# Placement of the tile-2 PE partial-sum merge in the vector row loop, and pacing of the pool engine's side chain

A Trainium2 kernel in raw Bass, reviewed for correctness before it was run.

## The reference

~~~python
import jax, jax.numpy as jnp
from jax import lax
import numpy as np
D_MODEL = 1024
BATCH = 1
SEQ = 512
DEPTH = 1
N_META = 16
D_MIX = D_MODEL
D_SC = D_MIX // 2
D_CF = D_MIX - D_SC
N_GROUPS_SC = 8
N_GROUPS_CF = 8
SC_WIDTH = 3
CF_WIDTH = 31
D_IN = 3 * D_SC + 2 * D_CF
PEER_HEADS = 8
PEER_N_KEYS = 128
PEER_N_EXPERTS = PEER_N_KEYS * PEER_N_KEYS
PEER_D_KEY = 256
PEER_D_HALF = PEER_D_KEY // 2
PEER_TOPK = 16
PEER_CHUNK = 256
EPS = 1e-6
def rms_norm(x, g):
    xf = x.astype(jnp.float32)
    y = xf * lax.rsqrt(jnp.mean(xf * xf, axis=-1, keepdims=True) + EPS)
    return (y * g.astype(jnp.float32)).astype(x.dtype)
def layer_norm(x, g, b):
    xf = x.astype(jnp.float32)
    mu = jnp.mean(xf, axis=-1, keepdims=True)
    var = jnp.mean(jnp.square(xf - mu), axis=-1, keepdims=True)
    y = (xf - mu) * lax.rsqrt(var + EPS)
    return (y * g.astype(jnp.float32) + b.astype(jnp.float32)).astype(x.dtype)
def causal_depthwise_conv(x, w):
    k, c = w.shape
    return lax.conv_general_dilated(
        x, w[:, None, :].astype(x.dtype), window_strides=(1,), padding=[(k - 1, 0)],
        dimension_numbers=("NWC", "WIO", "NWC"), feature_group_count=c)
def short_conv_mixer(xv, bg, cg, w_conv):
    return bg * causal_depthwise_conv(cg * xv, w_conv)
def conformer_conv_mixer(a, gate, w_dw, b_dw, ln_g, ln_b):
    u = a * jax.nn.sigmoid(gate)
    u = causal_depthwise_conv(u, w_dw) + b_dw
    return jax.nn.silu(layer_norm(u, ln_g, ln_b))
def peer_route(q, sub_keys):
    s1 = jnp.einsum("thd,hnd->thn", q[..., :PEER_D_HALF], sub_keys[:, 0])
    s2 = jnp.einsum("thd,hnd->thn", q[..., PEER_D_HALF:], sub_keys[:, 1])
    v1, i1 = lax.top_k(s1, PEER_TOPK)
    v2, i2 = lax.top_k(s2, PEER_TOPK)
    cand = (v1[..., :, None] + v2[..., None, :]).reshape(q.shape[:-1] + (PEER_TOPK * PEER_TOPK,))
    vals, pos = lax.top_k(cand, PEER_TOPK)
    e1 = jnp.take_along_axis(i1, pos // PEER_TOPK, axis=-1)
    e2 = jnp.take_along_axis(i2, pos % PEER_TOPK, axis=-1)
    idx = e1 * PEER_N_KEYS + e2
    gates = jax.nn.softmax(vals.astype(jnp.float32), axis=-1).astype(q.dtype)
    return idx, gates
def peer_experts(xc, idx, gates, u, v):
    u_sel = jnp.take(u, idx, axis=0)
    act = jax.nn.gelu(jnp.einsum("chkd,cd->chk", u_sel, xc))
    v_sel = jnp.take(v, idx, axis=0)
    return jnp.einsum("chk,chkd->cd", act * gates, v_sel)
def peer_layer(x, w_q, sub_keys, u, v):
    b, t, d = x.shape
    n_tok = b * t
    pad = (-n_tok) % PEER_CHUNK
    xf = jnp.pad(x.reshape(n_tok, d), ((0, pad), (0, 0)))
    q = (xf @ w_q).reshape(n_tok + pad, PEER_HEADS, PEER_D_KEY)
    idx, gates = peer_route(q, sub_keys)
    n_chunks = (n_tok + pad) // PEER_CHUNK
    xc = xf.reshape(n_chunks, PEER_CHUNK, d)
    idxc = idx.reshape(n_chunks, PEER_CHUNK, PEER_HEADS, PEER_TOPK)
    gc = gates.reshape(n_chunks, PEER_CHUNK, PEER_HEADS, PEER_TOPK)
    out = lax.map(lambda args: peer_experts(args[0], args[1], args[2], u, v), (xc, idxc, gc))
    return out.reshape(n_tok + pad, d)[:n_tok].reshape(b, t, d)
def first_inputs(seed: int = 0) -> dict:
    key = jax.random.key(seed)
    ks = jax.random.split(key, 20)
    f32 = jnp.float32
    nrm = lambda k, shape, s: (jax.random.normal(k, shape, f32) * s)
    gain = lambda k, shape: 1.0 + 0.02 * jax.random.normal(k, shape, f32)
    return {
        "x": nrm(ks[0], (BATCH, SEQ, D_MODEL), 1.0),
        "meta_tokens": nrm(ks[1], (N_META, D_MODEL), 1.0),
        "norm_mix_g": gain(ks[2], (DEPTH, D_MODEL)),
        "w_in": nrm(ks[3], (DEPTH, D_MODEL, D_IN), D_MODEL ** -0.5),
        "sc_conv_w": nrm(ks[4], (DEPTH, SC_WIDTH, D_SC), SC_WIDTH ** -0.5),
        "cf_conv_w": nrm(ks[5], (DEPTH, CF_WIDTH, D_CF), CF_WIDTH ** -0.5),
        "cf_conv_b": nrm(ks[6], (DEPTH, D_CF), 0.02),
        "cf_ln_g": gain(ks[7], (DEPTH, D_CF)),
        "cf_ln_b": nrm(ks[8], (DEPTH, D_CF), 0.02),
        "out_norm_g_sc": gain(ks[9], (DEPTH, D_SC)),
        "out_norm_g_cf": gain(ks[10], (DEPTH, D_CF)),
        "w_out": nrm(ks[11], (DEPTH, D_MIX, D_MODEL), D_MIX ** -0.5),
        "norm_ffn_g": gain(ks[12], (DEPTH, D_MODEL)),
        "peer_w_q": nrm(ks[13], (DEPTH, D_MODEL, PEER_HEADS * PEER_D_KEY), D_MODEL ** -0.5),
        "peer_sub_keys": nrm(ks[14], (DEPTH, PEER_HEADS, 2, PEER_N_KEYS, PEER_D_HALF), PEER_D_HALF ** -0.5),
        "peer_u": nrm(ks[15], (DEPTH, PEER_N_EXPERTS, D_MODEL), D_MODEL ** -0.5),
        "peer_v": nrm(ks[16], (DEPTH, PEER_N_EXPERTS, D_MODEL), PEER_HEADS ** -0.5),
        "final_norm_g": gain(ks[17], (D_MODEL,)),
    }
def first_block(x, meta_tokens, norm_mix_g, w_in, sc_conv_w, cf_conv_w, cf_conv_b, cf_ln_g, cf_ln_b,
              out_norm_g_sc, out_norm_g_cf, w_out, norm_ffn_g, peer_w_q, peer_sub_keys, peer_u, peer_v,
              final_norm_g):
    b = x.shape[0]
    meta = jnp.broadcast_to(meta_tokens[None].astype(x.dtype), (b, N_META, x.shape[-1]))
    h = jnp.concatenate([meta, x], axis=1)
    splits = [D_SC, 2 * D_SC, 3 * D_SC, 3 * D_SC + D_CF]
    for l in range(DEPTH):
        hn = rms_norm(h, norm_mix_g[l])
        proj = hn @ w_in[l]
        xv, bg, cg, ga, gg = jnp.split(proj, splits, axis=-1)
        y_sc = short_conv_mixer(xv, bg, cg, sc_conv_w[l])
        y_cf = conformer_conv_mixer(ga, gg, cf_conv_w[l], cf_conv_b[l], cf_ln_g[l], cf_ln_b[l])
        y = jnp.concatenate([rms_norm(y_sc, out_norm_g_sc[l]), rms_norm(y_cf, out_norm_g_cf[l])], axis=-1)
        h = h + y @ w_out[l]
        hn = rms_norm(h, norm_ffn_g[l])
        h = h + peer_layer(hn, peer_w_q[l], peer_sub_keys[l], peer_u[l], peer_v[l])
    h = rms_norm(h, final_norm_g)
    return h[:, N_META:]
FFN_HIDDEN = 2816
FFN_RESIDUAL_WEIGHT = 0.5
MLA_HEADS = 8
MLA_NOPE_DIM = 64
MLA_ROPE_DIM = 32
MLA_V_DIM = 64
Q_LORA_RANK = 192
KV_LORA_RANK = 128
ROPE_THETA = 10000.0
MAX_POS_OFFSET = 1024
FOX_HEADS = 8
FOX_HEAD_DIM = 64
FOX_WIDTH = FOX_HEADS * FOX_HEAD_DIM
FOX_BF_MIN = 1.0
FOX_BF_MAX = 6.0
MLA_WIDTH = MLA_HEADS * MLA_V_DIM
Q_BLOCK = 128
RMS_EPS = 1e-6
IN_SPLIT_SIZES = (Q_LORA_RANK, KV_LORA_RANK, MLA_ROPE_DIM,
                  FOX_WIDTH, FOX_WIDTH, FOX_WIDTH, FOX_HEADS,
                  D_MODEL, D_MODEL)
IN_WIDTH = sum(IN_SPLIT_SIZES)
def rms_norm_2(x, gain):
    xf = x.astype(jnp.float32)
    y = xf * lax.rsqrt(jnp.mean(xf * xf, axis=-1, keepdims=True) + RMS_EPS)
    return (y * gain.astype(jnp.float32)).astype(x.dtype)
def swiglu(x, w_gate, w_up, w_down):
    return (jax.nn.silu(x @ w_gate) * (x @ w_up)) @ w_down
def rope_tables(positions):
    half = MLA_ROPE_DIM // 2
    inv_freq = ROPE_THETA ** (-jnp.arange(half, dtype=jnp.float32) / half)
    ang = positions.astype(jnp.float32)[..., None] * inv_freq
    return jnp.cos(ang), jnp.sin(ang)
def apply_rotary(x, cos, sin):
    half = x.shape[-1] // 2
    xf = x.astype(jnp.float32)
    x1, x2 = xf[..., :half], xf[..., half:]
    return jnp.concatenate([x1 * cos - x2 * sin, x2 * cos + x1 * sin], axis=-1).astype(x.dtype)
def to_heads(t):
    return t.transpose(0, 2, 1, 3)
def from_heads(t):
    b, h, s, d = t.shape
    return t.transpose(0, 2, 1, 3).reshape(b, s, h * d)
def blocked_causal_attention(q, k, v, log_decay_cum=None):
    b, h, s, dk = q.shape
    dv = v.shape[-1]
    n_blocks = s // Q_BLOCK
    scale = dk ** -0.5
    k_pos = jnp.arange(s)
    def one_block(i):
        start = i * Q_BLOCK
        q_blk = lax.dynamic_slice_in_dim(q, start, Q_BLOCK, axis=2)
        logits = jnp.einsum('bhqd,bhkd->bhqk', q_blk, k,
                            preferred_element_type=jnp.float32) * scale
        if log_decay_cum is not None:
            c_q = lax.dynamic_slice_in_dim(log_decay_cum, start, Q_BLOCK, axis=2)
            logits = logits + (c_q[..., :, None] - log_decay_cum[..., None, :])
        q_pos = start + jnp.arange(Q_BLOCK)
        logits = jnp.where(k_pos[None, :] <= q_pos[:, None], logits, -jnp.inf)
        probs = jax.nn.softmax(logits, axis=-1)
        return jnp.einsum('bhqk,bhkd->bhqd', probs.astype(v.dtype), v)
    out = lax.map(one_block, jnp.arange(n_blocks))
    return out.transpose(1, 2, 0, 3, 4).reshape(b, h, s, dv)
def mla_mixer(q_lat, kv_lat, k_rope, cos, sin, q_lat_norm, w_qb, kv_lat_norm, w_kvb,
              q_nope_gain, q_rope_gain, k_nope_gain, k_rope_gain):
    b, s, _ = q_lat.shape
    q = (rms_norm_2(q_lat, q_lat_norm) @ w_qb).reshape(b, s, MLA_HEADS, MLA_NOPE_DIM + MLA_ROPE_DIM)
    q_nope = rms_norm_2(q[..., :MLA_NOPE_DIM], q_nope_gain)
    q_rope = apply_rotary(rms_norm_2(q[..., MLA_NOPE_DIM:], q_rope_gain),
                          cos[:, :, None, :], sin[:, :, None, :])
    kv = (rms_norm_2(kv_lat, kv_lat_norm) @ w_kvb).reshape(b, s, MLA_HEADS, MLA_NOPE_DIM + MLA_V_DIM)
    k_nope = rms_norm_2(kv[..., :MLA_NOPE_DIM], k_nope_gain)
    v = kv[..., MLA_NOPE_DIM:]
    k_r = apply_rotary(rms_norm_2(k_rope, k_rope_gain), cos, sin)
    k_r = jnp.broadcast_to(k_r[:, :, None, :], (b, s, MLA_HEADS, MLA_ROPE_DIM))
    q_full = jnp.concatenate([q_nope, q_rope], axis=-1)
    k_full = jnp.concatenate([k_nope, k_r], axis=-1)
    out = blocked_causal_attention(to_heads(q_full), to_heads(k_full), to_heads(v))
    return from_heads(out)
def fox_mixer(fq, fk, fv, f_logit, q_gain, k_gain, b_f):
    b, s, _ = fq.shape
    q = rms_norm_2(fq.reshape(b, s, FOX_HEADS, FOX_HEAD_DIM), q_gain)
    k = rms_norm_2(fk.reshape(b, s, FOX_HEADS, FOX_HEAD_DIM), k_gain)
    v = fv.reshape(b, s, FOX_HEADS, FOX_HEAD_DIM)
    log_f = jax.nn.log_sigmoid((f_logit + b_f).astype(jnp.float32))
    c = jnp.cumsum(log_f, axis=1).transpose(0, 2, 1)
    out = blocked_causal_attention(to_heads(q), to_heads(k), to_heads(v), c)
    return from_heads(out)
def second_inputs(seed: int = 0) -> dict:
    key = jax.random.key(seed)
    ks = iter(jax.random.split(key, 40))
    f32 = jnp.float32
    def w(shape, fan_in):
        return jax.random.normal(next(ks), (DEPTH,) + shape, f32) * (fan_in ** -0.5)
    def gain(*shape):
        return 1.0 + 0.02 * jax.random.normal(next(ks), (DEPTH,) + shape, f32)
    x = jax.random.normal(next(ks), (BATCH, SEQ, D_MODEL), f32)
    offsets = jax.random.randint(next(ks), (BATCH, 1), 0, MAX_POS_OFFSET, dtype=jnp.int32)
    positions = (offsets + jnp.arange(SEQ, dtype=jnp.int32)[None, :]).astype(jnp.int32)
    return {
        "x": x,
        "positions": positions,
        "ffn1_norm": gain(D_MODEL),
        "ffn1_w_gate": w((D_MODEL, FFN_HIDDEN), D_MODEL),
        "ffn1_w_up": w((D_MODEL, FFN_HIDDEN), D_MODEL),
        "ffn1_w_down": w((FFN_HIDDEN, D_MODEL), FFN_HIDDEN),
        "mix_norm": gain(D_MODEL),
        "w_in": w((D_MODEL, IN_WIDTH), D_MODEL),
        "mla_q_lat_norm": gain(Q_LORA_RANK),
        "mla_w_qb": w((Q_LORA_RANK, MLA_HEADS * (MLA_NOPE_DIM + MLA_ROPE_DIM)), Q_LORA_RANK),
        "mla_kv_lat_norm": gain(KV_LORA_RANK),
        "mla_w_kvb": w((KV_LORA_RANK, MLA_HEADS * (MLA_NOPE_DIM + MLA_V_DIM)), KV_LORA_RANK),
        "mla_q_nope_gain": gain(MLA_NOPE_DIM),
        "mla_q_rope_gain": gain(MLA_ROPE_DIM),
        "mla_k_nope_gain": gain(MLA_NOPE_DIM),
        "mla_k_rope_gain": gain(MLA_ROPE_DIM),
        "fox_q_gain": gain(FOX_HEAD_DIM),
        "fox_k_gain": gain(FOX_HEAD_DIM),
        "fox_b_f": jax.random.uniform(next(ks), (DEPTH, FOX_HEADS), f32, FOX_BF_MIN, FOX_BF_MAX),
        "w_branch_mla": w((MLA_WIDTH, D_MODEL), MLA_WIDTH),
        "w_branch_fox": w((FOX_WIDTH, D_MODEL), FOX_WIDTH),
        "b_gate": 0.02 * jax.random.normal(next(ks), (DEPTH, 2, D_MODEL), f32),
        "w_o": w((D_MODEL, D_MODEL), D_MODEL),
        "ffn2_norm": gain(D_MODEL),
        "ffn2_w_gate": w((D_MODEL, FFN_HIDDEN), D_MODEL),
        "ffn2_w_up": w((D_MODEL, FFN_HIDDEN), D_MODEL),
        "ffn2_w_down": w((FFN_HIDDEN, D_MODEL), FFN_HIDDEN),
    }
def second_block(x, positions, ffn1_norm, ffn1_w_gate, ffn1_w_up, ffn1_w_down, mix_norm, w_in,
              mla_q_lat_norm, mla_w_qb, mla_kv_lat_norm, mla_w_kvb, mla_q_nope_gain,
              mla_q_rope_gain, mla_k_nope_gain, mla_k_rope_gain, fox_q_gain, fox_k_gain,
              fox_b_f, w_branch_mla, w_branch_fox, b_gate, w_o, ffn2_norm, ffn2_w_gate,
              ffn2_w_up, ffn2_w_down):
    split_points = [int(p) for p in np.cumsum(IN_SPLIT_SIZES)[:-1]]
    cos, sin = rope_tables(positions)
    for l in range(DEPTH):
        x = x + FFN_RESIDUAL_WEIGHT * swiglu(rms_norm_2(x, ffn1_norm[l]),
                                             ffn1_w_gate[l], ffn1_w_up[l], ffn1_w_down[l])
        h = rms_norm_2(x, mix_norm[l])
        proj = h @ w_in[l]
        (q_lat, kv_lat, k_rope, fq, fk, fv, f_logit,
         g_mla, g_fox) = jnp.split(proj, split_points, axis=-1)
        y_mla = mla_mixer(q_lat, kv_lat, k_rope, cos, sin, mla_q_lat_norm[l], mla_w_qb[l],
                          mla_kv_lat_norm[l], mla_w_kvb[l], mla_q_nope_gain[l],
                          mla_q_rope_gain[l], mla_k_nope_gain[l], mla_k_rope_gain[l])
        y_fox = fox_mixer(fq, fk, fv, f_logit, fox_q_gain[l], fox_k_gain[l], fox_b_f[l])
        mixed = (jax.nn.sigmoid(g_mla + b_gate[l, 0]) * (y_mla @ w_branch_mla[l])
                 + jax.nn.sigmoid(g_fox + b_gate[l, 1]) * (y_fox @ w_branch_fox[l]))
        x = x + mixed @ w_o[l]
        x = x + FFN_RESIDUAL_WEIGHT * swiglu(rms_norm_2(x, ffn2_norm[l]),
                                             ffn2_w_gate[l], ffn2_w_up[l], ffn2_w_down[l])
    return x
def setup_inputs(seed=0):
    out = dict(first_inputs(seed))
    for name, value in second_inputs(seed + 1).items():
        if name != "x":
            out[name + "_2"] = value
    return out
def reference(
    x, meta_tokens, norm_mix_g, w_in, sc_conv_w, cf_conv_w, cf_conv_b, cf_ln_g, cf_ln_b,
    out_norm_g_sc, out_norm_g_cf, w_out, norm_ffn_g, peer_w_q, peer_sub_keys, peer_u, peer_v,
    final_norm_g, positions_2, ffn1_norm_2, ffn1_w_gate_2, ffn1_w_up_2, ffn1_w_down_2,
    mix_norm_2, w_in_2, mla_q_lat_norm_2, mla_w_qb_2, mla_kv_lat_norm_2, mla_w_kvb_2,
    mla_q_nope_gain_2, mla_q_rope_gain_2, mla_k_nope_gain_2, mla_k_rope_gain_2, fox_q_gain_2,
    fox_k_gain_2, fox_b_f_2, w_branch_mla_2, w_branch_fox_2, b_gate_2, w_o_2, ffn2_norm_2,
    ffn2_w_gate_2, ffn2_w_up_2, ffn2_w_down_2,
):
    x = first_block(
        x, meta_tokens, norm_mix_g, w_in, sc_conv_w, cf_conv_w, cf_conv_b, cf_ln_g, cf_ln_b,
        out_norm_g_sc, out_norm_g_cf, w_out, norm_ffn_g, peer_w_q, peer_sub_keys, peer_u,
        peer_v, final_norm_g,
    )
    return second_block(
        x, positions_2, ffn1_norm_2, ffn1_w_gate_2, ffn1_w_up_2, ffn1_w_down_2, mix_norm_2,
        w_in_2, mla_q_lat_norm_2, mla_w_qb_2, mla_kv_lat_norm_2, mla_w_kvb_2, mla_q_nope_gain_2,
        mla_q_rope_gain_2, mla_k_nope_gain_2, mla_k_rope_gain_2, fox_q_gain_2, fox_k_gain_2,
        fox_b_f_2, w_branch_mla_2, w_branch_fox_2, b_gate_2, w_o_2, ffn2_norm_2, ffn2_w_gate_2,
        ffn2_w_up_2, ffn2_w_down_2,
    )
_drawn_inputs = setup_inputs
def setup_inputs(seed=0):
    import zlib
    import numpy as np
    out = dict(_drawn_inputs(seed))
    spreads = {}
    factors = {'cf_ln_b': 2.936,
     'out_norm_g_sc': 3.05,
     'out_norm_g_cf': 2.974,
     'norm_ffn_g': 2.762,
     'ffn1_norm_2': 6.613,
     'mix_norm_2': 8.0,
     'mla_q_lat_norm_2': 8.0,
     'mla_kv_lat_norm_2': 8.0,
     'mla_q_nope_gain_2': 8.0,
     'mla_q_rope_gain_2': 8.0,
     'mla_k_nope_gain_2': 8.0,
     'mla_k_rope_gain_2': 8.0,
     'fox_q_gain_2': 8.0,
     'fox_k_gain_2': 8.0,
     'b_gate_2': 38.303,
     'ffn2_norm_2': 19.834}
    for name, (base, spread) in spreads.items():
        noise = np.random.default_rng([zlib.crc32(name.encode()), seed]).standard_normal(out[name].shape)
        drawn = base * np.exp(spread * noise) if base else spread * noise
        out[name] = __import__('jax').numpy.asarray(drawn.astype(out[name].dtype))
    for name, factor in factors.items():
        out[name] = (out[name] * factor).astype(out[name].dtype)
    return out
~~~

## The kernel before

This version passed the check below.

Parts that the change does not touch are left out, as marked.

~~~python
from contextlib import ExitStack
import numpy as np
import concourse.bass as bass
from concourse import mybir
P = 128
F = mybir.dt.float32
U = mybir.dt.uint32
I32 = mybir.dt.int32
R = mybir.dt.float32r
BF = mybir.dt.bfloat16
ALU = mybir.AluOpType
ACT = mybir.ActivationFunctionType
X = mybir.AxisListType.X
EPS = 1e-6
D = 1024
NT = 4
NEG = -3.0e38
C0 = 0.7978845608028654
MAGIC = 12582912.0
TWO_PI = 6.283185307179586
C1 = 6.28125
C2 = float(np.float32(round((TWO_PI - C1) * 2 ** 22) / 2 ** 22))
C3 = float(np.float32(TWO_PI - C1 - C2))
ROWS = {}
COLS = {}
# ... lines 26 to 31 left out
NROW = lay(ROWS, [("g_ffn", 1024), ("g_fin", 1024), ("qr", 32), ("kr", 32), ("bf", 8), ("inv", 16), ("iota", 16)])
NCOL = lay(COLS, [("g_mix", 8), ("sc", 12), ("cf", 124), ("cf_b", 4), ("ln_g", 4), ("ln_b", 4), ("g_sc", 4),
                  ("g_cf", 4), ("g_f1", 8), ("g_m2", 8), ("g_ql", 2), ("g_kv", 1), ("bg", 16), ("g_f2", 8),
                  ("fq", 1), ("fk", 1), ("mq", 1), ("mk", 1), ("g_fc", 8)])
CHUNKS = {}
NCHUNK = lay(CHUNKS, [("cf", 4), ("sc", 4), ("bg", 2), ("wout", 4), ("wq", 8), ("keys", 1), ("f1", 22), ("d1", 12),
# ... lines 38 to 48 left out
FIRST_LOADS = ([(("cf", 0), "pair", 6)] + [(("cf", 1 + i), "raw", i) for i in range(3)] + [(("sc", i), "pair", i) for i in range(4)]
               + [(("bg", i), "pair", 4 + i) for i in range(2)]
               + [(("wout", k), "pair", i) for i, k in enumerate((0, 2, 1, 3))])
ORDER = ([(k, 2048) for k in [("wq", 2), ("sc", 0), ("sc", 1), ("sc", 2), ("wq", 3), ("sc", 3), ("bg", 0), ("wq", 4),
                              ("bg", 1), ("wq", 5), ("wout", 0), ("wout", 2), ("wq", 6), ("wq", 7), ("wout", 1), ("wout", 3)]]
         + [(("wr", i), 2048) for i in range(8)] + chain_order("A") + chain_order("B"))
SPLIT_LATE = ("f1", "d1", "lat", "fqkv", "gate", "br", "wo", "f2", "d2")
# ... lines 56 to 61 left out
W = {}
SPLITS = []
# ... lines 64 to 67 left out
EARLY = 0
NPAIR = 7
PAIRS = 512
HALF = 256
START_ROW = 264
PACE = ((64, 3.95), (25, 3.4), (28, 2.1), (36, 3.05), (22, 2.8), (64, 3.95), (PAIRS, 2.6))
def clock(row):
    at, left = 0.0, row - START_ROW
    if left < 0:
# ... lines 77 to 82 left out
LAST_ON_PE = PAIRS - 7
ON_PE = [i < HALF + 8 or LAST_ON_PE <= i < PAIRS - 2 for i in range(PAIRS)]
SLOTS = 16
ROUTES = ([[n + 1] for n in range(9)] + [[10, 16], [11, 17], [12, 18], [13, 19], [14, 20], [15, 21], [22],
          [23, 24], [25, 26], [27], [28, 29], [30, 31]] + [[]] * 11)
ROUTE_AT = [0] * 32
ROUTE_ROW = {0: -1, **{r: 16 * n + ROUTE_AT[n] + 8 * x for n, rs in enumerate(ROUTES) for x, r in enumerate(rs)}}
RANK = {r: k for k, r in enumerate(ROUTE_ROW)}
STEPS = [6 if n < 8 else 5 if n < 16 else 4 for n in range(32)]
LATE = {r: (row >= 128) + (row >= 256) for r, row in ROUTE_ROW.items()}
TOP_ROW = {r: ROUTE_ROW[r] + 3 + LATE[r] for r in range(1, 32)}
PERM_ROWS = {r: (ROUTE_ROW[r] + 4 + 2 * LATE[r], ROUTE_ROW[r] + 6 + 2 * LATE[r]) for r in range(1, 16)}
BACK_ROWS = {r: (ROUTE_ROW[r] + 7 + 2 * LATE[r], ROUTE_ROW[r] + 9 + 2 * LATE[r]) for r in range(1, 16)}
PE_USES = [i // 2 if i <= HALF else HALF // 2 + sum(ON_PE[HALF:i]) for i in range(PAIRS + 1)]
ADDED = [max(0, i - HALF - sum(ON_PE[HALF:i])) for i in range(PAIRS + 1)]
PIECES = [(name, c, j) for name, n in (("cf", 4), ("sc", 4), ("bg", 2)) for c in range(n) for j in range(2)]
PIECE_ROWS = [(1, 3), (3, 5), (7, 9), (11, 13), (15, 17), (17, 19), (21, 21), (25, 27), (27, 29), (31, 31), (33, 35), (35, 37),
              (41, 43), (43, 45), (47, 47), (49, 51)]
Q_ROW = {2: 5, 3: 23, 4: 37, 5: 53, 6: 62, 7: 76}
SC_SQUARES, SC_OUT = 59, [61, 63, 65, 67, 71, 73]
MEAN, VAR = 70, 74
CALLS = [(0, 1, 2), (1, 1, NT), (2, 1, NT), (0, 2, NT)] + [(h, 1, NT) for h in range(3, 8)]
CALL_ROW = [106, 116, 126, 136, 146, 156, 166, 176, 186]
CALL_OF = {(h, t): c for c, (h, a, b) in enumerate(CALLS) for t in range(a, b)}
# ... lines 107 to 109 left out
class Plan:
    def __init__(self):
        self.fills, self.outs, self.at, self.uses, self.clock = [0] * 8, [0] * 8, 0, {}, 0.0
    def add(self, stage, banks, us=0.0, told=True):
        each = us if isinstance(us, tuple) else (us,) * len(banks)
        n = sum(1 for k in self.uses if k[0] == stage)
        for j, b in enumerate(banks):
            self.fills[b] += told
            self.outs[b] += 1
            self.clock += each[j]
            self.uses[stage, n + j] = Use(b, self.outs[b] - 1, self.fills[b], self.outs[b], self.clock)
    def ring(self, stage, n, us=0.0):
        self.add(stage, [(self.at + j) % 8 for j in range(n)], us)
        self.at = (self.at + n) % 8
PREP = {("q", 0): 0, ("k", 0): 2, ("tq", 0): 4, ("tk", 0): 6, ("q", 1): 8, ("k", 1): 10, ("tq", 1): 12, ("tk", 1): 14}
GATE_AT = {"A": {1: (16, 17), 2: (23, 24), 3: (25, 26), 4: (27, 28), 5: (29, 30), 6: (31, 32), 7: (33, 34)},
           "B": {1: (4, 8), 2: (16, 17), 3: (23, 24), 4: (25, 26), 5: (27, 28), 6: (30, 32), 7: (34, 36)}}
SPLIT_AT = {14: ("gate", 0), 17: ("gate", 1), 20: ("gate", 2), 25: ("gate", 3), 27: ("gate", 4),
            29: ("gate", 5), 33: ("gate", 6), 37: ("gate", 7)}
def plan_banks():
# ... lines 130 to 164 left out
    p.add("mix", [4, 5], told=False)
    p.clock = 0.0
    for x in "AB":
        p.at = 6
        def ffn(f):
            p.clock += 8.0
            p.ring(f"norm{f}{x}", 4, 1.5)
            if x == "A":
# ... lines 173 to 177 left out
        ffn(1)
        p.clock += 8.0
        for stage, n, us in (("norm_m", 4, 1.5), ("lat", 2, (10.5, 2.5)), ("fq", 2, (10.5, 3.5)), ("ratem", x == "B", 0.0),
                             ("fk", 2, (10.5, 3.5)),
# ... lines 182 to 233 left out
ENDS = chunk_ends()
# ... lines 235 to 240 left out
class Paced:
    def __init__(self, steps):
        self.steps, self.due = steps, next(steps)
    def until(self, us):
        while self.due is not None and self.due <= us:
            self.due = next(self.steps, None)
def program(nc, x, meta, wts, uv, rows, cols, pos, ident, tri, mask, out):
    with ExitStack() as ctx:
        def sb(name, shape, dt=F):
            return ctx.enter_context(nc.sbuf_tensor(name, shape, dt))
        def sem(name):
            return ctx.enter_context(nc.semaphore(name))
        B = plan_banks().uses
        bank = [ctx.enter_context(nc.psum_tensor(f"bank{i}", [P, 512], F)) for i in range(8)]
# ... lines 255 to 270 left out
        NA = (nc.sbuf_usable_end - base) // 4 // 16 * 16
        sb("arena", [P, (nc.sbuf_top - nc.sbuf_base) // 4 - 32])
        RAW = NA - 3 * 2048
        LOW = RAW - 2 * 4096
# ... lines 275 to 329 left out
        MISC, CHAIN, PAIR = 2048, 3584, RAW - 2048 * NPAIR
# ... lines 331 to 343 left out
        XTR = ar("xt_rest", CHAIN + 5120, 8 * REST).rearrange("p (k t) -> p k t", k=8)
        YTR = ar("yt_rest", S1, 8 * REST).rearrange("p (k t) -> p k t", k=8)
        upadr, zpadr = by_tap("upad_rest", S1 + 3072, 30 + REST), by_tap("zpad_rest", 0, 2 + REST)
        WIDE = S1 + 3072 + 4 * (30 + REST)
# ... lines 348 to 353 left out
        S = ar("scores", S0, 8192).rearrange("p (t g n) -> p t g n", t=4, g=16)
        HN = [ar(f"hn{t}", a, 1024) for t, a in enumerate((CHAIN + 10240, CHAIN + 10240, 0, 1024))]
        HD = [[ar(f"hd{t}{j}", a + 1024 * j, 1024) for j in range(2)] for t, a in enumerate((CHAIN, S0))]
        HT = ar("ht", CHAIN + 4096, 4096).rearrange("p (t k n) -> p t k n", t=4, k=8)
        QS = [ar(f"qs{i}", CHAIN + 8192 + 256 * i, 256) for i in range(2)]
        QT = [ar(f"qt{i}", CHAIN + 8192 + 1024 * i, 1024).rearrange("p (s t) -> p s t", s=2) for i in range(2)]
# ... lines 360 to 379 left out
        LAYER = CHAIN + 6144
        assert LAYER + 12544 <= PAIR - 2048 + 2 * 256
        KFT = {x: ar(f"kft{x}", a, 2048).rearrange("p (h t) -> p h t", h=8) for x, a in zip("AB", (CHAIN, PAIR))}
        KMT = {x: ar(f"kmt{x}", a + 2048, 2048).rearrange("p (h t) -> p h t", h=8) for x, a in zip("AB", (CHAIN, PAIR))}
        VV = {x: ar(f"vv{x}", a + 4096, 1024).rearrange("p (t n) -> p t n", t=2) for x, a in zip("AB", (CHAIN, PAIR))}
        VM = {x: ar(f"vm{x}", a + 5120, 1024).rearrange("p (t n) -> p t n", t=2) for x, a in zip("AB", (CHAIN, PAIR))}
        FT = ar("ft", LAYER, 2048).rearrange("p (k t) -> p k t", k=8)
        H = ar("hidden", LAYER + 2048, 5632).rearrange("p (f t) -> p f t", f=22)
        frow = [ar(f"frow{i}", LAYER + 7680 + 1024 * i, 1024) for i in range(2)]
        fsg = [ar(f"fsg{i}", LAYER + 9728 + 256 * i, 256) for i in range(4)]
        QFT = ar("qft", LAYER + 2048, 2048).rearrange("p (h t) -> p h t", h=8)
        QMT = ar("qmt", LAYER + 4096, 2048).rearrange("p (h t) -> p h t", h=8)
        TMP = ar("tmp", LAYER + 6144, 1024)
        QM = [ar(f"qm{i}", LAYER + 7168 + 768 * i, 768).rearrange("p (h n) -> p h n", h=8) for i in range(2)]
        FQ = ar("fq", LAYER + 7168, 2 * 8 * 66).rearrange("p (t h n) -> p t h n", t=2, h=8)
        FK = ar("fk", LAYER + 8704, 2 * 8 * 66).rearrange("p (t h n) -> p t h n", t=2, h=8)
        YM = [ar(f"ym{i}", LAYER + 8704 + 512 * i, 512) for i in range(2)]
        PTB = {"A": [ar(f"pta{i}", LAYER + 9728 + 256 * i, 256) for i in range(4)],
               "B": [ar(f"ptb{i}", LAYER + 12544 + 512 * i if i < 3 else MISC, 512) for i in range(4)]}
        assert LAYER + 12544 + 3 * 512 <= PAIR
        PB = {"A": [rowt[:, 256 * i:256 * i + 256] for i in range(4)],
              "B": [rowt[:, 512 * i:512 * i + 512] for i in range(4)]}
        YFT = ar("yft", LAYER + 10752, 1024).rearrange("p (k t) -> p k t", k=4)
        LAT = ar("lat", LAYER + 10752, 2 * 360).rearrange("p (t n) -> p t n", t=2)
        QLT = ar("qlt", LAYER + 11776, 512).rearrange("p (k t) -> p k t", k=2)
        KLT = ar("klt", LAYER + 12288, 256)
        YMT = ar("ymt", LAYER + 2048, 1024).rearrange("p (k t) -> p k t", k=4)
        SIGS = {x: [ar(f"sig{x}{i}", LAYER + a, 256 * n) for i, (a, n) in enumerate(places)]
                for x, places in (("A", ((12544, 2), (3072, 4), (6144, 10))), ("B", ((9728, 4), (3072, 2), (6144, 10))))}
        SIG = {x: [s[:, a:a + 256] for s in pieces for a in range(0, s.shape[1], 256)] for x, pieces in SIGS.items()}
        MT = ar("mt", LAYER, 2048).rearrange("p (k t) -> p k t", k=8)
# ... lines 411 to 417 left out
        FTS = {"1": [FT2[0], ar("ft_early", LAYER + 10752, 8 * HALF, R).rearrange("p (k t) -> p k t", k=8)], "m": FT2, "2": parted("ft_late", CHAIN, CHAIN + 2048, 8)}
# ... lines 419 to 421 left out
        RATE = {"1": rowt[:, HALF:2 * HALF], "2": rowt[:, HALF:2 * HALF], "m": ar("rate_m", LAYER + 14080, HALF)}
        assert LAYER + 14080 + HALF <= PAIR
        LF, LA, LB, CC = (small(32).rearrange("p (t h) -> p t h", t=4) for _ in range(4))
        PF = small(4)
# ... lines 426 to 440 left out
        NORMS = {0: 0, "hn": 5, "1A": 9, "mA": 11, "2A": 13, "1B": 15, "mB": 17, "2B": 19}
        FINAL = 21
        T0 = {"A": 0, "B": 2}
        NTH = {"A": 0, "B": 1}
# ... lines 445 to 475 left out
        def loads(e):
            def chunk(c):
# ... lines 478 to 486 left out
                e.dma_start(wbufs[c.slot][:, 0:c.n], wts[at_, :, 0:c.n]).then_inc(w_in[c.slot], 16)
            def first(n):
                (name, k), place, slot = FIRST_LOADS[n]
                if name == "wout":
# ... lines 491 to 499 left out
            e.dma_start(colt[:], cols).then_inc(const_in, 16)
            first(0)
            for t in range(1, NT):
                first(t)
                e.dma_start(resid[:, t, :], x[t * P:(t + 1) * P, :]).then_inc(x_in[t], 16)
            for n in range(4, 10):
                first(n)
            for dst, src in ((onest, ident[1]), (ones1, ident[2]), (trit, tri), (maskf, mask), (rowt, rows),
                             (postt, pos)):
# ... lines 509 to 512 left out
            for n in range(10, 14):
                first(n)
            def store(p):
                for h in range(2):
# ... lines 517 to 529 left out
        def products(e):
# ... lines 531 to 774 left out
            for i in range(LAST_ON_PE):
# ... lines 776 to 783 left out
                for strand in strands:
                    strand.until(i)
            def piece(key, k):
                c = W[key]
# ... lines 788 to 1044 left out
        def vector(e):
# ... lines 1046 to 1103 left out
            T = TILE0_TOKENS
# ... lines 1105 to 1385 left out
            def gate_scaled(c):
                o, out_ = filled(e, "gateB", c)
                taken(e, "ratemB", 0)
                at, first = 0, 2 * c
                for piece in SIGS["B"]:
                    n = piece.shape[1] // HALF
                    if 0 <= first - at < n:
                        dst = piece[:, (first - at) * HALF:(first - at + 2) * HALF]
                    at += n
                tt(dst.rearrange("p (j t) -> p j t", j=2), o[:].rearrange("p (j t) -> p j t", j=2),
# ... lines 1396 to 1437 left out
            def chain(p):
# ... lines 1439 to 1561 left out
                if p == "A":
                    ga, gb = COLS["g_fc"][0], COLS["g_f1"][0]
                    tt(colt[:, ga:ga + 8], colt[:, ga:ga + 8], colt[:, gb:gb + 8], ALU.mult).then_inc(v_step, vs_.up())
                    yield clock(507)
                    mean_of("1B", 0)
                    yield clock(508)
                    mine()
                    turned_gained("1B", 0, "g_f1", nearly)
                    yield clock(510)
                    turned_rest("1B", 0, nearly)
            def scaled_row(c, t, dst, gname):
# ... lines 1573 to 1658 left out
                    taken(e, "S1", h)
                else:
                    c = CALL_OF[h, t_]
                    taken(e, "S3", 2 * c)
                    taken(e, "S3", 2 * c + 1)
                for s in range(2):
                    mine()
                    yield from top16(vals[:, s, :], idu[:, s, :], S[:, t_, 2 * h + s, :])
                mine()
                tt(cand.rearrange("p (a b) -> p a b", a=16), vals[:, 0, :].unsqueeze(2).to_broadcast([P, 16, 16]),
                   vals[:, 1, :].unsqueeze(1).to_broadcast([P, 16, 16]), ALU.add).then_inc(v_step, vs_.up())
                yield
                mine()
                if n >= SLOTS:
                    used(16 * (n - SLOTS + 1))
                yield from top16(gat[:, r, :], pu, cand, topped)
                e.wait_ge(topped, RANK[n] + 1)
                ts(pu2[:, 0, :], pu, 4, None, ALU.logical_shift_right).then_inc(v_step, vs_.up())
                ts(pu2[:, 1, :], pu, 15, None, ALU.bitwise_and).then_inc(v_step, vs_.up())
                yield
                oh = ohb.rearrange("p (s k j) -> p s k j", s=2, k=16)
                mine()
                tt(oh, pu2.unsqueeze(3).to_broadcast([P, 2, 16, 16]),
                   row("iota").unsqueeze(1).unsqueeze(1).to_broadcast([P, 2, 16, 16]),
                   ALU.is_equal).then_inc(v_step, vs_.up())
                yield
                mine()
                tt(oh, oh, idu.unsqueeze(2).to_broadcast([P, 2, 16, 16]), ALU.mult).then_inc(v_step, vs_.up())
                yield
                mine()
                e.tensor_reduce(ef, oh, X, ALU.add).then_inc(v_step, vs_.up())
                yield
                mine()
                if n < SLOTS:
                    if n >= 2:
                        taken(e, "perm", 2 * n - 4)
                    stt(ixf[n % 2], ef[:, 0, :], 128.0, ef[:, 1, :], ALU.mult, ALU.add).then_inc(routed, 1)
                else:
                    stt(idx[:, r, :], ef[:, 0, :], 128.0, ef[:, 1, :], ALU.mult, ALU.add).then_inc(routed, 1)
            def lists_back(r, m):
                o, out_ = filled(e, "perm", 2 * r + m)
                e.tensor_copy((gat if m else idx)[:, r, :].rearrange("p (q j) -> p q j", j=2),
                              o[:, 0:16].rearrange("p (j q) -> p q j", j=2)).then_inc(out_, 1)
            def dot(i):
                b = pair[i % NPAIR]
                if i in (0, 128):
                    for m in range(4):
                        taken(e, "hd", i // 32 + m)
                landed(e, i)
                x_ = HD[i // 128][i % 2] if i < HALF else HN[i // 128]
                e.tensor_tensor_reduce(b[:, 0:1024], b[:, 0:1024], x_, 1.0, 0.0, ALU.mult, ALU.add,
                                       actv[:, i % 8:i % 8 + 1]).then_inc(dotted, 1)
            def add_row(i):
                r = resid[:, i // 128, :]
                e.wait_ge(weighed, i + 1)
                if ADDED[i]:
                    e.wait_ge(added, ADDED[i])
                stt(r, pair[i % NPAIR][:, 1024:2048], wgt[:, i % 8:i % 8 + 1], r, ALU.mult, ALU.add).then_inc(added, 1)
            def mixed_in(t, n):
                used(n)
                for h in range(2):
                    b = B["mix", 2 * t + h]
                    r = resid[:, t, h * 512:(h + 1) * 512]
                    tt(r, bank[b.bank][:], r, ALU.add).then_inc(outs[b.bank], 1)
            def final_mean(t):
                c = FINAL + t
                e.wait_ge(fin_sq, t + 1)
                ts(nqs[:, c:c + 1], nss[:, c:c + 1], 1.0 / D, EPS, ALU.mult, ALU.add).then_inc(fin_ms, 1)
            def final_row(t):
                e.wait_ge(fin_rs, t + 1)
                scaled_row(FINAL + t, t, resid[:, t, :], "g_fin").then_inc(x2_done, 1)
            for _ in route(0):
                pass
            lists_back(0, 0)
            pump(5)
            lists_back(0, 1)
            filled(e, "q1", 1)
            e.wait_ge(v_step, zkept_at)
            e.tensor_copy(zpadr[:, :, 0:2], zkept).then_inc(heads_kept, 1)
            first, steps = Paced(chain("A")), iter(())
            strands = Paced(rest()), Paced(later()), Paced(long_conv())
            for n in range(32):
                for k in range(16):
                    if k % 8 == ROUTE_AT[n]:
                        steps = route(ROUTES[n][k // 8]) if k // 8 < len(ROUTES[n]) else iter(())
                    i = 16 * n + k
                    dot(i)
                    if i == PAIRS - 2:
                        row_used(e, PAIRS - 4)
                        split(EARLY, (0,))
                    if i >= 2 and not ON_PE[i - 2]:
                        add_row(i - 2)
                    for _ in range(STEPS[n]):
                        next(steps, None)
                    for r, rows_ in BACK_ROWS.items():
                        for m in range(2):
                            if rows_[m] == i:
                                lists_back(r, m)
                    for strand in strands:
                        strand.until(i)
                    if i == HALF + 12:
                        mixed_in(2, i - 1)
                        for h in range(2):
                            taken(e, "mix", 4 + h)
                    if n and n % 8 == 0:
                        if k == (5 if n == 8 else 1) and n <= 16:
                            mixed_in(n // 8 - 1, 16 * n)
                        if k == (9 if n == 8 else 4):
                            final_mean(n // 8 - 1)
                        if k == (13 if n == 8 else 7):
                            final_row(n // 8 - 1)
                    first.until(clock(i))
            add_row(PAIRS - 2)
            mixed_in(3, PAIRS - 1)
            for h in range(2):
                taken(e, "mix", 6 + h)
            add_row(PAIRS - 1)
            first.until(1e9)
            turned_gained("1B", 1, "g_fc", nearly)
            turned_rest("1B", 1, nearly)
            split(EARLY, (1,))
            final_mean(NT - 1)
            final_row(NT - 1)
            split(EARLY + 1, (0,))
            mean_of("1B", 1)
            split(EARLY + 1, (1,))
            c = NORMS["1B"] + 1
            e.wait_ge(n_rs, c + 1)
            tt(nrs[:, c:c + 1], nrs[:, c:c + 1], nrs[:, FINAL + 3:FINAL + 4], ALU.mult).then_inc(v_step, vs_.up())
            mine()
            halved_rates("1B")
            for _ in chain("B"):
                pass
        def scalar(e):
            ss = Count()
            def act(o, i, f, **kw):
                return e.activation(o, i, f, **kw)
            def rounded(s):
                if s is not None:
                    c = SPLITS[s]
                    e.wait_ge(w_in[c.slot], c.landed)
                    if half_was(s) >= 0:
                        through(e, SPLITS[half_was(s)].key)
                    for m in range(2):
                        cut = slice(m * c.n // 2, (m + 1) * c.n // 2)
                        act(half(s)[:, 0, cut], wbufs[c.slot][:, cut], ACT.Copy).then_inc(w_hi, 1)
            def squared(k, i, src, sq, n=P):
                c = NORMS[k] + i
                if i:
                    e.wait_ge(n_sq, c)
                act(sq[0:n, :], src, ACT.Square, accum_out=nss[0:n, c:c + 1]).then_inc(n_sq, 1)
            def row_first(i):
                e.wait_ge(x_in[i - 1], 16) if i else e.wait_ge(meta_in, 16)
                src, n = (h0[0:16, :], 16) if i == 0 else (resid[:, i - 1, :], P)
                squared(0, i, src, sqb0, n)
            def row_scaled(i):
                src, n = (h0[0:16, :], 16) if i == 0 else (resid[:, i - 1, :], P)
                c = NORMS[0] + i
                e.wait_ge(n_rs, c + 1)
                if i >= 3:
                    filled(e, "norm0", 2 * (i - 2) + 1)
                act((h0 if i == 0 else hs[i % 2])[0:n, :], src, ACT.Copy, scale=nrs[0:n, c:c + 1]).then_inc(n_row, 1)
            def rest_turned(i):
                for q in range(2):
                    o, out_ = filled(e, "norm0", 2 * i + q)
                    for j in range(4):
                        k = 4 * q + j
                        ins = act(XTR[:, k, (i - 2) * P:(i - 1) * P], o[:, j * P:(j + 1) * P], ACT.Copy, scale=col("g_mix", k))
                    ins.then_inc(out_, 1)
            made = [0]
            def factor(n):
                o, _ = filled(e, "w0", n)
                if n >= 2:
                    taken(e, "w0", n - 2)
                a, f = (TILE0_TOKENS, ACT.Sigmoid) if n < 4 else (0, ACT.Copy)
                act(tmp0[n % 2], o[:, a:a + TILE0_TOKENS], f).then_inc(tmp_made, 1)
            def tap(dst, src, wname, k, ct, bias, base_, n):
                w0 = COLS[wname][0] + ct * k
                w, s = colt[:, w0:w0 + 1], src[:, ct, base_:base_ + n]
                if bias is None:
                    act(dst, s, ACT.Copy, scale=w).then_inc(first_tap, 1)
                else:
                    act(dst, s, ACT.Identity, scale=w, bias=bias).then_inc(first_tap, 1)
            def cf_tap(ct):
                taken(e, "w0", ct)
                tap(YT0[:, 4 + ct, :], upad0, "cf", 31, ct, col("cf_b", ct), 16, P)
            def sc_tap(ct):
                taken(e, "w0", 4 + ct)
                tap(YT0[:, ct, :], zpad0, "sc", 3, ct, None, 16, P)
            row_first(0)
            row_first(1)
            row_scaled(0)
            row_scaled(1)
            e.wait_ge(padded, 3)
            row_first(2)
            factor(0)
            cf_tap(0)
            for i in (2, 3, 4):
                row_scaled(i)
                factor(i - 1)
                cf_tap(i - 1)
                if i < 4:
# ... lines 1861 to 2058 left out
            def chain(p):
# ... lines 2060 to 2172 left out
                if p == "A":
                    yield clock(505)
                    experts_done(2)
                    squared("1B", 0, resid[:, 2, :], frow[0])
                    yield clock(509)
                    turned_first("1B", 0, nearly)
            def head_q(c):
# ... lines 2180 to 2313 left out
            gates(0)
            first, strands = Paced(chain("A")), (Paced(heads()), Paced(rest()), Paced(calls()))
            for n in range(32):
                for k in range(16):
                    i, j = 16 * n + k, (16 * n + k) % 8
                    weigh(i)
                    if ON_PE[i]:
                        if i >= 8:
                            row_used(e, i - 8)
                        e.wait_ge(weighed, i + 1)
                        if i < HALF:
                            act(diag[j][:, 0:64], id2, ACT.Copy, scale=wgt[:, j:j + 1]).then_inc(diagd, 1)
                        else:
                            act((diag if i < LAST_ON_PE else late_diag)[j], idt[:], ACT.Copy, scale=wgt[:, j:j + 1]).then_inc(diagd, 1)
                    for r, row_ in TOP_ROW.items():
                        if row_ == i:
                            gates(r)
                    if k == (7 if n == 8 else 2) and n and n % 8 == 0:
                        final_row(n // 8 - 1)
                    for strand in strands:
                        strand.until(i)
                    first.until(clock(i))
                    if i == PAIRS - 3:
                        row_used(e, PAIRS - 5)
                        rounded(EARLY)
            first.until(1e9)
            final_row(NT - 1)
            turned_first("1B", 1, nearly)
            rounded(EARLY + 1)
            e.wait_ge(x2_done, NT)
            squared("1B", 1, resid[:, 3, :], frow[1])
            rates_spread("1B")
            for _ in chain("B"):
                pass
        def pool(e):
            def rate(k, i, n=P):
                c = NORMS[k] + i
                e.wait_ge(n_ms, c + 1)
                e.tensor_tensor(nrs[0:n, c:c + 1], nqs[0:n, c:c + 1], mh[0:n, 0:1], ALU.pow).then_inc(n_rs, 1)
            e.wait_ge(padded, 1)
            for i in range(5):
                rate(0, i, P if i else 16)
            def y_rate(stage, n, a, b_):
                taken(e, stage, n)
                e.tensor_tensor(yrs[:, a:b_], yms[:, a:b_], mh[:, a:b_], ALU.pow).then_inc(y_rs, 1)
            y_rate("ms", 0, 0, 1)
            y_rate("mc", 0, 4, 5)
            def rates(k):
                for i in range(2):
                    yield when("norm" + k if k[0] != "m" else "norm_" + k, 0) - 16.0
                    rate(k, i)
            def chain(p):
                t0, nth = T0[p], NTH[p]
                def head_rate(j):
                    e.wait_ge(hn_ms, j + 1)
                    e.tensor_tensor(sm8[(3 * j + 2) % 12], sm8[(3 * j + 1) % 12], mh[:], ALU.pow).then_inc(hn_rs, 1)
                if p == "A":
                    yield from rates("1" + p)
                else:
                    rate("1B", 1)
                yield from rates("m" + p)
                for j, k in enumerate((t0, 4 + t0, 8 + t0)):
                    yield when("fq" + p, 0)
                    e.wait_ge(lat_ms, 3 * nth + j + 1)
                    e.tensor_tensor(qr_[:, k:k + 2], qi_[:, k:k + 2], mh[:, 0:2], ALU.pow).then_inc(lat_rs, 1)
                for j, (which, i) in enumerate((("fq", 0), ("fq", 1), ("fk", 0), ("fk", 1))):
                    yield when(which + p, i) + 3.0
                    head_rate(10 * nth + j)
                for j, n in enumerate((2, 2, 5, 13, 13, 16)):
                    yield when("look" + p, n)
                    head_rate(10 * nth + 4 + j)
                yield from rates("2" + p)
                if p == "A":
                    yield clock(505)
                    rate("1B", 0)
            rate("hn", 0)
            def final_rate(t):
                c = FINAL + t
                e.wait_ge(fin_ms, t + 1)
                e.tensor_tensor(nrs[:, c:c + 1], nqs[:, c:c + 1], mh[:, 0:1], ALU.pow).then_inc(fin_rs, 1)
            def gates(n):
                r = n % SLOTS
                e.wait_ge(expd, RANK[n] + 1)
                e.tensor_tensor(sm[:, r, 2:3], sm[:, r, 1:2], minus, ALU.pow).then_inc(g_step, 1)
                e.wait_ge(g_step, n + 1)
                e.tensor_scalar(gat[:, r, :], gat[:, r, :], sm[:, r, 2:3], 0.5, ALU.mult, ALU.mult).then_inc(gated, 1)
            def rest():
                yield 70
                y_rate("ms", 1, 1, 4)
                for stage, t, due in (("m", 1, 97), ("m", 2, 101), ("s", 1, 102), ("m", 3, 105), ("s", 2, 106), ("s", 3, 110)):
                    yield due
                    if stage == "m":
                        y_rate("mc", t, 4 + t, 5 + t)
                    else:
                        rate("hn", t)
            e.wait_ge(padded, 4)
            gates(0)
            first, between = Paced(chain("A")), Paced(rest())
            for i in range(PAIRS):
                n, k = divmod(i, 16)
                first.until(clock(i - 8))
                between.until(i)
                for r in range(1, SLOTS):
                    if i == TOP_ROW[r] + 6:
                        gates(r)
                if k == 0:
                    if n < SLOTS:
                        taken(e, "perm", 2 * n)
                    else:
                        e.wait_ge(routed, RANK[n] + 1)
                if i < 4:
                    filled(e, "ycf" if i > 1 else "ysc", i % 2)
                elif i < 6:
                    filled(e, "w0", 4 + i)
                elif i < NPAIR:
                    filled(e, "R", 1)
                else:
                    row_used(e, i - NPAIR)
                e.indirect_dma_start(pair[i % NPAIR], None, uv, bass.IndirectOffsetOnAxis(
                    ap=idx[:, n % SLOTS, k:k + 1], axis=0)).then_inc(pairs_in[i % NPAIR], 16)
                if n >= SLOTS and k == 1:
                    gates(n)
                if i > 128 and i % 128 == (15 if i < 256 else 11):
                    final_rate(i // 128 - 1)
            first.until(1e9)
            final_rate(NT - 1)
            for _ in chain("B"):
                pass
        block = ctx.enter_context(nc.Block())
        @block.sync
        def _(e):
            loads(e)
        @block.tensor
        def _(e):
            products(e)
        @block.vector
        def _(e):
            vector(e)
        @block.scalar
        def _(e):
            scalar(e)
        @block.gpsimd
        def _(e):
            pool(e)
def arrange(i):
    a = {k: np.asarray(v) for k, v in i.items()}
    n = NCHUNK
    w = np.zeros((n, P, 2048), np.float32)
    def put(name, k, block):
        kt = -(-block.shape[0] // P)
        dst = w[CHUNKS[name][0] + k]
        for j in range(kt):
            b = block[j * P:(j + 1) * P]
            dst[0:b.shape[0], j * b.shape[1]:(j + 1) * b.shape[1]] = b
    wi = a["w_in"][0]
    for c in range(4):
        s = slice(c * P, (c + 1) * P)
        put("cf", c, np.concatenate([wi[:, 1536:2048][:, s], wi[:, 2048:2560][:, s]], 1))
        put("sc", c, np.concatenate([wi[:, 0:512][:, s], wi[:, 1024:1536][:, s]], 1))
    for c in range(2):
        put("bg", c, wi[:, 512 + 256 * c:768 + 256 * c])
    def token_major(name, m, base=0):
        kq = -(-m.shape[0] // 512)
        for h in range(m.shape[1] // 512):
            for q in range(kq):
                put(name, base + h * kq + q, m[q * 512:(q + 1) * 512, h * 512:(h + 1) * 512])
    token_major("wout", a["w_out"][0])
    for c in range(8):
        put("wq", c, a["peer_w_q"][0][:, c * 256:(c + 1) * 256])
    put("keys", 0, np.transpose(a["peer_sub_keys"][0], (3, 0, 1, 2)).reshape(P, 2048))
    for f, d, s in (("f1", "d1", "ffn1"), ("f2", "d2", "ffn2")):
        for c in range(22):
            put(f, c, np.concatenate([a[s + w_][0][:, c * P:(c + 1) * P] for w_ in ("_w_gate_2", "_w_up_2")], 1))
        token_major(d, a[s + "_w_down_2"][0])
    w2 = a["w_in_2"][0]
    lat = np.concatenate([w2[:, 0:352], w2[:, 1888:1896]], 1)
    for q in range(2):
        put("lat", q, lat[q * 512:(q + 1) * 512])
    token_major("fqkv", w2[:, 352:1888])
    for c in range(8):
        put("gate", c, w2[:, 1896 + 256 * c:2152 + 256 * c])
    put("qb", 0, a["mla_w_qb_2"][0])
    put("kvb", 0, a["mla_w_kvb_2"][0])
    for hf in range(2):
        put("br", 2 * hf + 1, a["w_branch_mla_2"][0][:, hf * 512:(hf + 1) * 512])
        put("br", 2 * hf, a["w_branch_fox_2"][0][:, hf * 512:(hf + 1) * 512])
    token_major("wo", a["w_o_2"][0])
    rows = np.zeros((P, NROW), np.float32)
    half = 16
    inv = (np.float32(10000.0) ** (-np.arange(half, dtype=np.float32) / np.float32(half))).astype(np.float32)
    for name, v in (("g_ffn", a["norm_ffn_g"][0]), ("g_fin", a["final_norm_g"]), ("qr", a["mla_q_rope_gain_2"][0]),
                    ("kr", a["mla_k_rope_gain_2"][0]), ("bf", a["fox_b_f_2"][0]), ("inv", inv), ("iota", np.arange(16, dtype=np.float32))):
        at, m = ROWS[name]
        rows[:, at:at + m] = v[None, :]
    cols = np.zeros((P, NCOL), np.float32)
    def putc(name, v):
        at, m = COLS[name]
        cols[:, at:at + m] = v
    for name, v in (("g_mix", a["norm_mix_g"][0]), ("cf_b", a["cf_conv_b"][0]), ("ln_g", a["cf_ln_g"][0]),
                    ("ln_b", a["cf_ln_b"][0]), ("g_sc", a["out_norm_g_sc"][0]), ("g_cf", a["out_norm_g_cf"][0]),
                    ("g_f1", a["ffn1_norm_2"][0]), ("g_m2", a["mix_norm_2"][0]), ("g_f2", a["ffn2_norm_2"][0]),
# ... lines 2515 to 2536 left out
def kernel(**inputs):
# ... lines 2538 to 2541 left out
    for name, a in arrange(inputs).items():
        arrays[f"in_{name}"] = a
        args[name] = nc.dram_tensor(f"in_{name}", a.shape, mybir.dt.from_np(a.dtype), kind="ExternalInput").ap()
    out = nc.dram_tensor("out_0", (512, 1024), F, kind="ExternalOutput").ap()
# ... lines 2546 to 2549 left out
~~~

## The change

The change retunes two points in the loop over 512 expert rows. The vector engine folds the PE's partial sum for token tile 2 (banks 4 and 5) into the residual three rows later. It asks for the same row count as before, so it should no longer stall while the PE finishes its last tile-2 rows. The pool engine runs its steps of the second block's chain two rows later, so that row gathers are issued ahead of the small `pow` operations.

~~~diff
--- before.py
+++ after.py
@@ -1755,10 +1755,10 @@
                             if rows_[m] == i:
                                 lists_back(r, m)
                     for strand in strands:
                         strand.until(i)
-                    if i == HALF + 12:
-                        mixed_in(2, i - 1)
+                    if i == HALF + 15:
+                        mixed_in(2, HALF + 11)
                         for h in range(2):
                             taken(e, "mix", 4 + h)
                     if n and n % 8 == 0:
                         if k == (5 if n == 8 else 1) and n <= 16:
@@ -2410,9 +2410,9 @@
             gates(0)
             first, between = Paced(chain("A")), Paced(rest())
             for i in range(PAIRS):
                 n, k = divmod(i, 16)
-                first.until(clock(i - 8))
+                first.until(clock(i - 10))
                 between.until(i)
                 for r in range(1, SLOTS):
                     if i == TOP_ROW[r] + 6:
                         gates(r)
~~~

## The check

The check is the build for the chip, then a run in the instruction-level simulator with its race detector on. The run must end, and the outputs must be finite and agree with the reference within bounds. The ways it can end:

A. it passes
B. a data race: two accesses to the same memory (SBUF, PSUM or DRAM) that nothing orders, a PSUM bank conflict among them
C. a semaphore race: a wait that different increments can meet, or an increment or clear that is not ordered with a wait and can change what the wait sees
D. deadlock or hang: instructions wait on each other for ever, whether the build finds the cycle, the simulator stops, or the run times out
E. NaN or inf turns up in an output or on the way
F. wrong values: finite, but they differ from the reference by more than the check allows
G. a read of memory that was never written or still holds another tile's data, or an access out of bounds
H. the build refuses the kernel: no space, an operand or instruction that the hardware rules do not allow, or a check of the builder such as low-precision accumulation
I. the chip stops the program with an error

## The review, before the run

**Merge of tile 2 into `resid` (least trust).** Tile 2 is rows 256..383. `ON_PE` sends rows 256..263 to the PE, into the mix banks. From row 264 the vector engine adds rows itself with `stt(r, ..., r, ...).then_inc(added, 1)`, where `r = resid[:, 2, :]`. `mixed_in(2, n)` reads and rewrites the same 1024 columns on the same engine.

The body of `used` is not shown, but its callers fix its meaning. `mixed_in(3, PAIRS - 1)` directly follows `add_row(PAIRS - 2)`. `ADDED[511]` = 255 − 13 = 242, which counts exactly the adds through row 510. So `used(n)` means every row below n, on the PE and in `added`.

Before the change, at i = 268:
- `add_row(266)` has just been issued.
- `used(267)` asks for `ADDED[267]` = 267 − 256 − 8 = 3, which is rows 264, 265 and 266. The newest add is covered.

After the change, at i = 271:
- `add_row(269)` has just been issued. Its own wait, `ADDED[269]` = 5, covers rows through 268 only.
- `used(HALF + 11)` still asks for 3, which already holds. Covering row 269 needs `ADDED[270]` = 6, which the old `i - 1` would have given.

Something else could cover row 269 if a later vector instruction were issued and then waited on before the merge. This kernel does rely on in-order completion: `rest_turned` increments on the last of four copies only.
- Route steps: `route(24)` starts at k = 8 with four steps per row. With about five steps per `top16` it has roughly 21, so it ends near k = 13. Even seven per `top16` gives 27, ending at k = 14. None is left at k = 15.
- `lists_back`: the last row is 224 + 9 + 2 = 235.
- Strands: the visible schedules end well below 256.
- `first.until(clock(i))` comes after the merge.
- `landed` for `dot(271)` comes before `add_row(269)`.

So `tt(r, bank[b.bank][:], r, ALU.add)` reads and writes columns that `add_row(269)` may still be writing. The Trainium skill's VectorE page says that the drain between DVE operations does not make a same-engine read-after-write safe. The code follows that rule: `add_row` waits on `added`, and `taken(e, "mix", 4 + h)` holds the next add behind the merge.

**PE side of the merge.** `PE_USES[267]` = 128 + 8 = 136, which includes row 263. Reading banks 4 and 5 is ordered after the matmuls.

**Later release of banks 4 and 5.** Chain A starts its ring at bank 6, and the four norm fills take 6, 7, 0 and 1, until 14 µs. Bank 4 comes three fills later. `clock(270)` = 23.7 µs is the last chain time the vector engine serves before the merge. A vector wait on bank 4's fill probably falls after it. The stage costs are not shown, so some hang risk stays.

**Pool pacing.** A step due at `clock(r)` now runs at row r + 10. Reaching that point needs row r + 2 used. A vector consumer blocked at row r2 has adds through r2 − 2, so it needs r2 ≥ r + 4, where r + 2 was enough before. The norm rates have a 16 µs lead, about four rows at 3.95 µs. The head rates at `when(...) + 3.0` are tighter. These come later than row 271. Producers get two more rows of slack.

**Semaphore counts.** No increment is added or removed. The pool keeps its order of steps, and `outs` for banks 4 and 5 gets the same increments.

**Shapes, dtypes, space.** Unchanged.

**Numerics.** Only the order of float additions into tile 2 moves. A stale read would lose part of row 269, but the race detector should report first.

A 0.16, B 0.70, C 0.02, D 0.09, E 0.005, F 0.02, G 0.003, H 0.001, I 0.001

Forecast: B.

## The result

The version failed with a data race.

~~~text
RaceCondition: Single-core race (core 0)
READ(resid) without proper synchronization with prior op WRITE(resid) which is DVE instruction #1484, but this READ is only synchronized with DVE instructions through #1481.
Prior Instruction I-11856 : DVE TensorScalarPtr wait:S[row_added]>=5 out=[dt.float32@resid_set+2048:[[4096, 128], [1, 1024]]] in=[dt.float32@pair3_57_set+1024:[[2048, 128], [1, 1024]], dt.float32@smalls_set+141:[[1100, 128], [1, 1]], dt.float32@resid_set+2048:[[4096, 128], [1, 1024]]] op0=AluOpType.mult reverse0=False op1=AluOpType.add reverse1=False apply_transpose=False is_tensor_scalar_addr=False is_scalar_tensor_tensor=True is_tensor_tensor_scan=False negate_second_output=False  update:S[row_added]++1
Current Instruction I-11859 : DVE TensorTensor wait:S[row_added]>=3 out=[dt.float32@resid_set+2048:[[4096, 128], [1, 512]]] in=[dt.float32@bank4_set:[[512, 128], [1, 512]], dt.float32@resid_set+2048:[[4096, 128], [1, 512]]] op=AluOpType.add  update:S[bank4_out]++1
~~~

## The repair

A later version passed the same check. Against the failing version:

~~~diff
--- before.py
+++ after.py
@@ -1751,19 +1751,19 @@
                     for _ in range(STEPS[n]):
                         next(steps, None)
                     for r, rows_ in BACK_ROWS.items():
                         for m in range(2):
                             if rows_[m] == i:
                                 lists_back(r, m)
                     for strand in strands:
                         strand.until(i)
                     if i == HALF + 15:
-                        mixed_in(2, HALF + 11)
+                        mixed_in(2, i - 1)
                         for h in range(2):
                             taken(e, "mix", 4 + h)
                     if n and n % 8 == 0:
                         if k == (5 if n == 8 else 1) and n <= 16:
                             mixed_in(n // 8 - 1, 16 * n)
                         if k == (9 if n == 8 else 4):
                             final_mean(n // 8 - 1)
                         if k == (13 if n == 8 else 7):
                             final_row(n // 8 - 1)
~~~

## Why

**The fault.** The change moves the tile-2 merge from `if i == HALF + 12:` to `if i == HALF + 15:` and writes its argument as `mixed_in(2, HALF + 11)`. The argument is passed to `used(n)`. The row loop keeps issuing `add_row` between the old place and the new one, but the count that the merge waits for stays the same.

**The arithmetic.** Tile 2 is rows 256 to 383, and `HALF` is 256. `ON_PE` is true for rows 256 to 263, so the vector engine adds rows from 264 on. `ADDED[i]` is therefore i − 256 − 8 for rows just above 264.

- Before the change, at trip 268, `add_row(266)` precedes the merge. `ADDED[267]` is 3, which is rows 264, 265 and 266. Every add issued so far is covered.
- After the change, at trip 271, `add_row(269)` precedes the merge. The merge still waits for 3.

**The tool's message.** It matches this count in the waits, the pair buffer, the bank and the residual columns.

- The prior instruction waits for `row_added>=5`, which is `ADDED[269]`.
- It reads `pair3`, and 269 mod `NPAIR` (7) is 3.
- It writes `resid_set+2048` over 1024 columns, which is token tile 2.

It is `add_row(269)`. The current instruction waits for `row_added>=3`, reads `bank4` and the first 512 of those columns, and updates `bank4_out`. It is the first half of `mixed_in(2, ...)`.

Rows 267 and 268 are not exposed, because `add_row(269)` itself waited for 5 on the same engine. Only row 269 is open, since, by the message, nothing that orders the merge waits for its increment, the sixth. The second half reads and writes the other 512 columns behind the same low count, so by the code it has the same gap. The check stopped at the first half.

**The repair.** One line changes: `mixed_in(2, HALF + 11)` becomes `mixed_in(2, i - 1)`. At trip 271 the argument is 270, and `ADDED[270]` is 270 − 256 − 8 = 6. The merge now waits for the increment that `add_row(269)` makes on completion. That is a real ordering from writer to reader, so it cures the fault rather than quieting the check. The form `i - 1` also ties the count to the trip, so the count stays right if the merge is moved again within the tile's vector-added rows.

**Lines that have nothing to do with it.** The PE side is the same for both arguments, because rows 264 to 269 are not on the PE: `PE_USES[267]` and `PE_USES[270]` are both 136. The pool change, `first.until(clock(i - 10))`, stays in the repaired version, which passes. The later position `HALF + 15` also stays, so the move passes the check once the count goes with it.

**What is not settled.** The body of `used` is left out above; its wait on `row_added` is confirmed by the message, the rest is inferred from its callers. Which instruction is DVE #1481, and what stands between #1481 and #1484, cannot be counted from the printed lines. No output of the failing version was compared with the reference.

## On a chip

Harm on a chip is possible but not shown: the Trainium skill's VectorE page says the drain between DVE operations does not make a same-engine read-after-write safe, and reports stale reads of a writer's last columns. For a read of a tile, its measured stale region is the tail, which here only the second half of the merge reads, one DVE operation later, and the page says one intervening operation removed the effect. So wrong values may never show on this layout, yet nothing in the code would guarantee it.

## The review in hindsight

The review was right, and it named both the pair of instructions and the counts the tool printed. The deciding step was to set the newest add issued before the merge against the count awaited: "Its own wait, `ADDED[269]` = 5, covers rows through 268 only" and "`used(HALF + 11)` still asks for 3". It then looked for another wait that might cover row 269: route steps, `lists_back`, the strands, and `landed`.

There is one small flaw. The in-order completion it says the kernel relies on is shown with `rest_turned`, which belongs to the scalar engine, while the question was about the vector engine. The conclusion does not hang on it. The tool's wording "only synchronized with DVE instructions through #1481" is consistent with that view.

The 0.09 for a hang, from the release of banks 4 and 5 and from the pool pacing, was hedged; for the banks the review said that the stage costs are not shown. The repaired version keeps both `HALF + 15` and `clock(i - 10)` and passes, so neither causes a hang in the check.

## What to carry to other kernels

When an operation is moved later in a loop, recompute the semaphore count it waits for at the new trip: work issued on the way may touch the same buffer. A count written as a constant can go stale by such a move, while one derived from the loop index moves with it. This holds also when writer and reader are on one engine, because issue order there is not completion: the reader needs an explicit drain or a wait that cannot be met before the writer has finished, such as one on the writer's own increment.
